# A change to a kernel

A Trainium2 kernel in Tile. Each change is traced through the code before it is run; then its result is given, and at the end why.

## The inputs

From the reference program:

~~~python
D_MODEL = 1024
BATCH = 1
SEQ = 256
DEPTH = 2
GRID_W = 64
CTX_LEN = 256
N_MIXERS = 2
N_EVEN = (DEPTH + 1) // 2
N_ODD = DEPTH // 2
CHUNK = 128
A_WIDTH = D_MODEL
A_GROUPS = 16
A_GROUP_CH = A_WIDTH // A_GROUPS
HEAD_DIM = 64
N_Q_HEADS = D_MODEL // HEAD_DIM
N_KV_HEADS = 4
Q_PER_KV = N_Q_HEADS // N_KV_HEADS
QKV_WIDTH = (N_Q_HEADS + 2 * N_KV_HEADS) * HEAD_DIM
WINDOW = 128
BLOCK = 128
ROPE_BASE = 10000.0
D_FF = (7 * D_MODEL) // 2
N_EXPERTS = 8
TOP_K = 2
EPS = 1e-6
NEG_INF = -1e30
kernel_name = 'hybrid_chunkmlp_swa_moe_dit'
_first_inputs = setup_inputs
_narrow_inputs = setup_inputs
~~~

The reference program's inputs, by name, type and shape:

~~~text
x: float32 [1, 256, 1024]
c: float32 [1, 1024]
ctx: float32 [1, 256, 1024]
c_ctx: float32 [1024]
ada_w: float32 [2, 1024, 6144]
ada_b: float32 [2, 6144]
norm_g: float32 [2, 2, 1024]
final_g: float32 [1024]
a_w_in: float32 [1, 1024, 2048]
a_v_g: float32 [1, 1024]
a_v_b: float32 [1, 1024]
a_w_s: float32 [1, 16, 128, 128]
a_b_s: float32 [1, 16, 128]
a_w_out: float32 [1, 1024, 1024]
b_w_qkv: float32 [1, 1024, 1536]
b_sink: float32 [1, 16]
b_w_out: float32 [1, 1024, 1024]
ffn_w_gate: float32 [1, 1024, 3584]
ffn_w_up: float32 [1, 1024, 3584]
ffn_w_down: float32 [1, 3584, 1024]
moe_w_router: float32 [1, 1024, 8]
moe_w_gate: float32 [1, 8, 1024, 3584]
moe_w_up: float32 [1, 8, 1024, 3584]
moe_w_down: float32 [1, 8, 3584, 1024]
~~~

## The kernel

This version passes the check below. Parts that the changes do not touch are left out, as marked.

~~~python
import numpy as np
import concourse.bass as bass
import concourse.tile as tile
from concourse import mybir
import concourse._compat as _compat
def _quiet(msg, *args, **kwargs):
    pass
_compat.warn_once_per_call_stack = _quiet
_compat.log.warn_once_per_call_stack = _quiet
F32 = mybir.dt.float32
F32R = mybir.dt.float32r
I32 = mybir.dt.int32
AF = mybir.ActivationFunctionType
OP = mybir.AluOpType
AX = mybir.AxisListType
PSUM = bass.MemoryType.PSUM
P = 128
D = 1024
# ... lines 19 to 29 left out
UNIT = 2048
# ... lines 31 to 48 left out
CYCLE = ('xgb0', 'xgb1', 'wsx', 'wst5', 'hc', 'wst2', 'wst4', 'yh', 'wst', 'wst', 'wst', 'wd', 'wd', 'wd', 'side0', 'wst3',
# ... lines 50 to 52 left out
ORDER = ('at', 'xgb0', 'xgb1', 'wsx', 'wst5', 'hc', 'wst2', 'wst4', 'yh')
PLACE = ('xgb', 'wst2', 'wst4', 'wst5', 'sg', 'at', 'yh')
# ... lines 55 to 66 left out
LEAVE = {'yh': 70, 'side1': 40}
GY = 2
TMM = (3,)
MODES = "SLSMMSMS"
# ... lines 71 to 73 left out
SLOTRANK = [-1] + [sum(MODES[1:].count(x) for x in "SML"[:"SML".index(m)]) + MODES[1:s + 1].count(m) - 1
                   for s, m in enumerate(MODES) if s]
CST = {}
def constants():
# ... lines 78 to 80 left out
    def add(name, a):
        nonlocal off
        a = np.asarray(a, np.float32).reshape(P, -1)
        CST[name] = (off, off + a.shape[1])
        off += a.shape[1]
# ... lines 86 to 93 left out
    for m, (n, k) in PARTS.items():
        add("place" + m, i[:, None] % n + n * np.arange(k)[None, :])
# ... lines 96 to 115 left out
def body(tc, nc, I, out, dbg=None):
# ... lines 117 to 119 left out
    V, A, PE = nc.vector, nc.scalar, nc.tensor
    from contextlib import ExitStack
    top = ExitStack()
    with top:
        con = top.enter_context(pool(name="con", bufs=1))
        psp = top.enter_context(pool(name="psum", bufs=1, space=PSUM))
        wst = top.enter_context(pool(name="wst", bufs=3))
# ... lines 127 to 130 left out
        def s2t(dt=F32):
            return ph.tile([P, 512], dt, name="s2", bufs=S2)
        def wtile():
            return ph.tile([P, UNIT], F32R, name="w", bufs=4)
        def wpair():
            return [wtile() for _ in range(2)]
# ... lines 137 to 140 left out
        def split(hi, lo, src):
            A.copy(hi, src)
            V.tensor_sub(lo, src, hi)
        def load_unit(src, shape):
            return fill(wst.tile([P, UNIT], F32, name="wst", bufs=3), src, shape)
        def view(t, shape):
            return t[:, :shape[0] * shape[1]].rearrange("p (a b) -> p a b", b=shape[1])
        def fill(t, src, shape):
            v = view(t, shape)
            cur["dma"] = nc.sync.dma_start(v, src).ins
            return v
        def weights(src, shape, load, pair, pieces):
            v = load(src, shape)
            hi, lo = (view(t, shape) for t in pair())
            size = shape[0] * shape[1] // pieces
            m = size // shape[1]
            for a in range(0, shape[0], max(m, 1)):
                w = min(shape[1], size)
                for b in range(0, shape[1], w):
                    x = [t[:, a:a + max(m, 1), b:b + w] for t in (hi, lo, v)]
                    if "late" in cur:
                        cur["late"].append(x)
                    else:
                        split(*x)
            return hi, lo
# ... lines 166 to 169 left out
        def some(parts, n):
            for x in parts[:n]:
                split(*x)
            del parts[:n]
        class Stream:
            def __init__(self, units, load=load_unit, pair=wpair, pieces=4):
                self.units = list(units)
                self.how = load, pair
                self.pieces = pieces
                self.ready = []
            def prepare(self, pair):
                src, shape, *pieces = self.units.pop(0)
                self.ready.append(weights(src, shape, self.how[0], pair, pieces[0] if pieces else self.pieces))
# ... lines 183 to 190 left out
        def by_rows(W, r0, k, c0, n):
            return W[r0:r0 + k * P, c0:c0 + n].rearrange("(k p) n -> p k n", p=P), (k, n)
# ... lines 193 to 206 left out
        cst2 = hp.tile([P, CONST.shape[1] - SHORT], F32, name="cst2")
# ... lines 208 to 214 left out
        cc = s2t()[0:32, :P]
# ... lines 216 to 219 left out
        vec = s2t()[:, :P]
# ... lines 221 to 227 left out
        def later_inputs():
# ... lines 229 to 234 left out
            V.tensor_copy(maskr[:, 0, :], C("mask0"))
            V.tensor_copy(maskr[:, 1, :], C("mask1"))
        def C(name):
            a, b = CST[name]
            return cst[:, a:b] if b <= SHORT else cst2[:, a - SHORT:b - SHORT]
        ident = C("ident")
        ones = C("ones")
        epst = con.tile([P, 2], F32, name="epst")
        V.memset(epst, EPS)
        hxt = ph.tile([P, UNIT], F32, name="hx", bufs=1)
        hx = [hxt[:, i * UNIT // 2:(i + 1) * UNIT // 2].rearrange("p (d t) -> p d t", d=4) for i in range(2)]
# ... lines 246 to 249 left out
        warm = s2t()
# ... lines 251 to 258 left out
        cs = s2t()[0:32, :P]
# ... lines 260 to 289 left out
        firsts = [t[:, i * UNIT:(i + 1) * UNIT] for t in (bp.tile([P, SLOT], F32, name="b16", bufs=NB) for _ in range(2))
                  for i in range(2)][:NFIRST]
        def dense_load(src, shape):
            return fill(firsts.pop(0), src, shape) if firsts else load_unit(src, shape)
# ... lines 294 to 298 left out
        def rpow(out_, in_):
            nc.gpsimd.tensor_tensor(out_, in_, half[:, :in_.shape[-1]], op=OP.pow)
        def squares(c):
            A.activation(vv[:, c, :], xtok[c], AF.Square, accum_out=r0[:, 0, c:c + 1])
        def first_scale(i):
# ... lines 304 to 306 left out
            dg = s2t()
# ... lines 308 to 324 left out
        def diagonals(column, m):
            dg = s2t()
# ... lines 327 to 329 left out
        def ada_first():
            sv = I["ada_w"][0].rearrange("(k p) (m d c) -> p k m d c", p=P, m=6, d=DT)
            for d in range(DT):
                t = wst.tile([P, UNIT], F32, name="wst")
# ... lines 334 to 341 left out
                ev = s2t()
# ... lines 343 to 354 left out
        def ada(l, cg):
            ps = mm_ps()
            for k in range(DT):
                u = load_unit(I["ada_w"][l, k * P:(k + 1) * P, cg * UNIT:(cg + 1) * UNIT].unsqueeze(1), (1, UNIT))
# ... lines 359 to 363 left out
            ev = s2t()
# ... lines 365 to 374 left out
            if n is not None:
# ... lines 376 to 379 left out
        def ada_sum(l, pairs):
# ... lines 381 to 388 left out
            def finish(ps, b0):
                ev = s2t()
# ... lines 391 to 400 left out
                if n is not None:
# ... lines 402 to 409 left out
            for pair in pairs:
                for w in range(2):
                    acc_ = [s2t() for _ in range(2)]
                    for kh in range(2):
                        u = load_unit(*by_rows(I["ada_w"][l], 512 * kh, 4, 1024 * pair + 512 * w, 512))
# ... lines 415 to 424 left out
                    def sums(pair=pair, w=w, acc_=acc_):
                        if w == 0:
                            waiting[pair] = mm_ps()
                        total(waiting[pair], w, acc_)
                        if w == 1:
                            todo.append((n + ADB, lambda: finish(waiting.pop(pair), 8 * pair)))
# ... lines 431 to 445 left out
        def stat(d, h):
            if d == 0:
                if h not in nst:
                    t = s2t()
# ... lines 450 to 452 left out
            sq = s2t()[:, :256]
# ... lines 454 to 469 left out
        def rnorm(h, r):
            dg = s2t()
# ... lines 472 to 478 left out
        def modulated(l, n, d, h, rb):
            tmp = s2t()
            V.tensor_mul(tmp[:, :256], hT(d, h), rb)
            hn = s2t()[:, :256]
            A.activation(hn, tmp[:, :256], AF.Identity, bias=mod(l, 3 * n, d, h), scale=G[l][n][:, d, h:h + 1])
            return hn
        def hn_tiles():
            return [slot(F32R, "p (d t) -> p d t", d=DT) for _ in range(2)]
        def norm_split(l, n, h, rb, hi, lo):
            for d in range(DT):
                split(hi[:, d, HS[h]], lo[:, d, HS[h]], modulated(l, n, d, h, rb))
        def residual(d, ps, l, i, h):
            V.scalar_tensor_tensor(hT(d, h), ps, mod(l, i, d, h), hT(d, h), op0=OP.mult, op1=OP.add)
        def project(hi, lo, evict, nfeed=0, look=1):
            ps = {}
            def mm(t, k):
# ... lines 495 to 497 left out
                mm3(ps[t], hi[:, k, ts], lo[:, k, ts], wh[:, k % 4, :], wl[:, k % 4, :], k == 0, k == DT - 1)
# ... lines 499 to 506 left out
        def project_heads(hi, lo, toks, evicts, after_k=lambda k: None):
            ps = {}
            def done(t):
                for i, evict in enumerate(evicts):
                    evict(t, ps[t][:, 256 * i:256 * i + 256])
            for kh in range(2):
# ... lines 513 to 515 left out
                for k, t in [(k, t) for t in toks for k in ks] if split_last else [(k, t) for k in ks for t in toks]:
# ... lines 517 to 519 left out
                    mm3(ps[t], hi[:, k, ts], lo[:, k, ts], u[0][:, k % 4, :], u[1][:, k % 4, :], k == 0, k == DT - 1)
# ... lines 521 to 527 left out
        def slot_pair():
            t = bp.tile([P, SLOT], F32R, name="b16", bufs=NB)
            return t[:, :UNIT], t[:, UNIT:2 * UNIT]
        Win, Wo, Wq, Wp = I["a_w_in"][0], I["a_w_out"][0], I["b_w_qkv"][0], I["b_w_out"][0]
        Wg, Wu, Wd = I["ffn_w_gate"][0], I["ffn_w_up"][0], I["ffn_w_down"][0]
        plan = [by_rows(Win, 512 * kh, 4, c0, 512) for c0 in (1024, 1536, 0, 512) for kh in range(2)]
# ... lines 534 to 539 left out
        plan += [by_rows(Wq, 512 * kh, 4, c0, 512) for c0 in (0, 1024) for kh in range(2)]
        plan += [by_rows(Wq, 0, 8, c0, 256) for c0 in (512, 768)]
        plan += [by_rows(Wp, 0, 8, 256 * b, 256) for b in range(4)]
        taken = {"n": 0}
        def dense_pair():
            i = taken["n"]
            taken["n"] += 1
            if SIDE[0] <= i < SIDE[1] and i % 3 == SIDE[2]:
                t = ph.tile([P, 4096], F32R, name="side", bufs=1)
                return t[:, :UNIT], t[:, UNIT:]
            return wpair()
        stream = Stream(plan, load=dense_load, pair=dense_pair)
        DENSE = 1
        hn_hi, hn_lo = hn_tiles()
        vs_hi, vs_lo = (slot(F32R, "p (t c) -> p t c", t=4) for _ in range(2))
        ut = side_slot(F32, "p (t c) -> p t c", t=4)
        first = ada_first()
        def first_norm(d, h):
            t = s2t()
# ... lines 559 to 561 left out
            split(hn_hi[:, d, HS[h]], hn_lo[:, d, HS[h]], hn)
        def first_project(evict):
# ... lines 564 to 581 left out
            for o, *arg in BEGIN.split():
# ... lines 583 to 597 left out
        vgv = wst.tile([P, UNIT], F32, name="wst")
# ... lines 599 to 609 left out
        for t in range(4):
# ... lines 611 to 613 left out
            split(vs_hi[:, t, :], vs_lo[:, t, :], vv[:, t, :])
# ... lines 615 to 618 left out
        for b in range(4):
# ... lines 620 to 622 left out
            split(wsT_hi[:, 4 * b:4 * b + 4, :], wsT_lo[:, 4 * b:4 * b + 4, :], pt.rearrange("p (g q) -> p g q", g=4))
# ... lines 624 to 633 left out
        def gated(d):
# ... lines 635 to 637 left out
            split(us_hi[:, d, :], us_lo[:, d, :], pt)
# ... lines 639 to 648 left out
        def out_proj(a, l, i, both, hooks, nfeed=0, each=None):
            full = slice(0, T) if both else HS[0]
            hs = (0, 1) if both else (0,)
# ... lines 652 to 655 left out
            def done(ps, d, h):
                residual(d, ps[:, HS[h]], l, i, h)
                stat(d, h)
                if each is not None:
                    each(d)
            ahead_ = 2 if both else 1
            for b in range(2):
                u = stream.take(ahead_)
                feed(nfeed)
                ps = [mm_ps() for _ in range(2)]
# ... lines 666 to 668 left out
                for d2 in range(2):
                    for h in hs:
                        done(ps[d2], 2 * b + d2, h)
            u = []
            ps = [mm_ps() for _ in range(4)]
            for h in hs:
                for d in range(4, DT):
# ... lines 676 to 684 left out
                    if h == hs[-1] and d - 4 in hooks:
# ... lines 686 to 730 left out
        for g in range(7):
# ... lines 732 to 736 left out
            def evict(which, f, ps):
                if which == "g":
                    sg[f] = s2t()
                    A.activation(sg[f], ps, AF.Silu)
                else:
                    V.tensor_mul(sg[f], sg[f], ps)
                    split(a[:, 0, f, :], a[:, 1, f, :], sg[f])
            for which in ("g", "u"):
                if g == 0 and which == "g":
                    u = []
                    ps = []
                    for fh in range(2):
                        u.append(stream.take(TK[fh]))
                        ps += [mm_ps() for _ in range(2)]
# ... lines 751 to 772 left out
            if prev is not None:
# ... lines 774 to 784 left out
        def rope(ps, c, nh):
            w = nh * 64
            t1 = s2t()
            t2 = s2t()
            co = C("cos")[:, c * 64:c * 64 + 64]
            si = C("sin")[:, c * 64:c * 64 + 64]
# ... lines 791 to 801 left out
        def k_evict(t, ps):
            k = rope(ps, t, NKV) if t < 2 else ps
            kk = k.rearrange("p (h e) -> p h e", e=64)
            ks = [s2t(F32R).rearrange("p (h a e) -> p h a e", h=NKV, a=2) for _ in range(2)]
# ... lines 806 to 820 left out
        def q_evict(kvh):
            def f(t, ps):
                q = rope(ps, t, 4).rearrange("p (h e) -> p h e", e=64)
                qs = s2t(F32R).rearrange("p (h a e) -> p h a e", h=4, a=2)
# ... lines 825 to 831 left out
        def scores(b, g):
            kvh, qc = batches[b]
            if g == 0:
                if b % 2:
                    t = ph.tile([P, UNIT], F32, name="w", bufs=4)
                    pp[b] = [t[:, 512 * h4:512 * h4 + 512] for h4 in range(4)]
                else:
                    pp[b] = [s2t() for h4 in range(4)]
# ... lines 840 to 851 left out
            hs = slice(4 * kvh + 2 * g, 4 * kvh + 2 * g + 2)
            V.scalar_tensor_tensor(mx[:, 2, :], mx[:, 0, :], 0.125, nsink[:, hs], op0=OP.mult, op1=OP.min)
            V.tensor_add(mx[:, 3, :], sinkb[:, hs], mx[:, 2, :])
# ... lines 855 to 879 left out
        def values(b):
# ... lines 881 to 888 left out
            split(oT[:, 0, 2 * kvh:2 * kvh + 2, qs_], oT[:, 1, 2 * kvh:2 * kvh + 2, qs_],
# ... lines 890 to 914 left out
        for o, *arg in ATTEND.split():
            ops[o](*map(int, arg))
        b16.__exit__(None, None, None)
        moe = pool(name="moe", bufs=1, reuse_waits="tile")
# ... lines 919 to 921 left out
        class Expert:
            def __init__(self, mode, col, arrays, e=None):
                self.mode, self.col, self.arrays, self.e = mode, col, arrays, e
                self.ya = None
            def slice(self, which, r0, k, c0, n, long=False):
                W = I["moe_w_" + which][0]
                rows_ = "(p k)" if long else "(k p)"
                if self.e is not None:
                    return W[self.e][r0:r0 + k * P, c0:c0 + n].rearrange(f"{rows_} n -> p k n", p=P)
                w = W[bass.ds(slot_expert(self.col), 1), r0:r0 + k * P, c0:c0 + n]
# ... lines 932 to 934 left out
            def long(self, w):
                return self.mode != "M" or w == 2048
        def slot_expert(s):
            if not ids:
                regs = nc.values_load_multi_w_load_instructions(ordi[0:1, 0:NE], engines=[mybir.EngineType.SP],
                                                                min_val=0, max_val=NE - 1)[1]
                ids.update(enumerate(regs))
            return ids[s]
        def expert_units(exs):
            last = None
            for ex in exs:
                c0 = 0
                for w in CH[ex.mode]:
                    k = max(2 * 1024 // w, 1)
                    for which in ("gate", "up"):
                        for r0 in range(0, D, k * P):
                            yield ex, (which, r0, k, c0, w), (k, w)
                    if last is not None:
                        yield from down_units(*last)
                    last = ex, c0, w
                    c0 += w
            yield from down_units(*last)
        def down_units(ex, c0, w):
            for r0 in range(c0, c0 + w, 2 * P):
                yield ex, ("down", r0, 2, 0, D, ex.long(w)), (2, D)
        SIZES = {"xgb": 2 * UNIT, "sg": 1536}
        def fill_half(t, i, src, shape):
            k, n = shape
            v = view(t, shape)
# ... lines 964 to 967 left out
        def in_halves(v):
            k = v.shape[1] // 2
            return [v[:, :k], v[:, k:]]
        order = [Expert(m, s, None, None if s else 0) for s, m in enumerate(MODES)]
        first_units = list(expert_units(order))
        units = list(first_units)
        early = {n: mp.tile([P, SIZES.get(n, UNIT)], F32, name=n, bufs=1) for n in PLACE}
        early["xgb0"], early["xgb1"] = early["xgb"][:, :UNIT], early["xgb"][:, UNIT:]
        early["hc"] = ph.tile([P, UNIT], F32, name="hc", bufs=1)
        early["wsx"] = ph.tile([P, UNIT], F32, name="wsx", bufs=1)
        def source(u):
            ex, what, shape = u
            return ex.slice(*what), shape
        loaded = [fill(early[n], *source(u)) for n, u in zip(ORDER, first_units)]
        last_early = cur["dma"]
        count = {"load": 0, "pair": 0}
        BUFS = {"wst": 3, "wst3": 1, "wd": NHALF - 2}
        def stages():
            i = len(loaded)
            split_ends = max((j for j, u in enumerate(units) if u[0].mode == "L"), default=0)
# ... lines 988 to 1001 left out
        def stage_load(n, u, behind_):
            src, shape = source(u)
            with tc.issue_after(last_early) if behind_ else ExitStack():
                if n in early:
                    return fill(early[n], src, shape)
                p = {"wst": wst, "wst3": cur.get("wst3"), "wd": mp}[n]
                return fill(p.tile([P, UNIT], F32, name=n, bufs=BUFS[n]), src, shape)
        class Halves:
            def __init__(self, units):
                self.units = list(units)
                self.ready = []
                self.raw = None
            def half(self):
                if self.raw is None:
                    u = self.units.pop(0)
                    v = moe_load(u)
                    if u[0].mode != "L":
# ... lines 1019 to 1025 left out
                i = count["pair"]
                count["pair"] += 1
                t = wtile() if i % NHALF >= NHALF - 2 else mp.tile([P, UNIT], F32R, name="wd", bufs=NHALF - 2)
                size = k // 2 * n
                hi, lo = (t[:, j * size:(j + 1) * size].rearrange("p (a b) -> p a b", b=n) for j in range(2))
                split(hi, lo, src)
                self.ready.append((hi, lo))
# ... lines 1033 to 1035 left out
            def take(self):
                self.ahead(2)
                r = [self.ready.pop(0) for _ in range(2)]
# ... lines 1039 to 1042 left out
        def row(u, k):
            m = u[0][0].shape[1]
# ... lines 1045 to 1048 left out
        ws = s2t()[:, :DT * NE].rearrange("p (k e) -> p k e", k=DT)
# ... lines 1050 to 1057 left out
        acct = {(c, h): s2t() for c in range(2) for h in range(2)}
# ... lines 1059 to 1087 left out
        early["side0"], early["side1"] = side[:, :UNIT], side[:, UNIT:]
        sums = early["side1"].rearrange("p (c d) -> p c d", c=2)
        for n in ("wx", "wy"):
            early[n] = ph.tile([P, UNIT], F32, name="w", bufs=4)
        early["hx"] = hxt
        fills = FILLS.split()
# ... lines 1094 to 1106 left out
        low = C("lower").rearrange("p (a b) -> p a b", a=NE).unsqueeze(1).to_broadcast([P, 2, NE, NE])
        other = lg.unsqueeze(2).to_broadcast([P, 2, NE, NE])
        mine = lg.unsqueeze(3).to_broadcast([P, 2, NE, NE])
        ta = s2t()[:, :4 * NE * NE].rearrange("p (c a b) -> p c a b", c=2, a=NE)
# ... lines 1111 to 1115 left out
        before, tied = ta[:, :, :, NE:], ta[:, :, :, :NE]
        V.tensor_tensor(tied, other, mine, op=OP.is_equal)
        V.tensor_tensor(before, other, mine, op=OP.is_gt)
        V.tensor_mul(tied, tied, low)
        V.tensor_reduce(rank, ta, axis=AX.X, op=OP.add)
        V.tensor_scalar(sel, rank, 1.5, None, op0=OP.is_lt)
        V.scalar_tensor_tensor(selr, rank, 1.5, rt.unsqueeze(2).to_broadcast([P, 2, NE]), op0=OP.is_lt, op1=OP.mult)
        g2ps = [mm_ps() for _ in range(2)]
# ... lines 1124 to 1130 left out
        PE.matmul(pp_[:, 0:16], C("before"), sel.rearrange("p c e -> p (c e)"), start=True, stop=False)
# ... lines 1132 to 1137 left out
        slots = con.tile([P, 4, 2, NE], F32, name="slots")
        def gating():
# ... lines 1140 to 1155 left out
            low = C("lower").rearrange("p (a b) -> p a b", a=NE)
            tb = s2t()[:, :2 * NE * (NE - 1)].rearrange("p (a b) -> p a b", a=NE)
# ... lines 1158 to 1160 left out
            V.tensor_tensor(tied, theirs, own, op=OP.is_equal)
# ... lines 1162 to 1167 left out
            V.tensor_tensor(M, ranks.unsqueeze(1).to_broadcast([P, NE, NE]),
                            C("slotrank").unsqueeze(2).to_broadcast([P, NE, NE]), op=OP.is_equal)
            tm = s2t().rearrange("p (a s e) -> p a s e", a=NE, s=NE)
# ... lines 1171 to 1174 left out
            t = s2t()
            t1, t2 = (t[:, i * 64:i * 64 + 64].rearrange("p (a b) -> p a b", a=NE) for i in range(2))
            o = t[:, 128:128 + NE]
            V.tensor_tensor(t1, M, C("iota")[:, :NE].unsqueeze(1).to_broadcast([P, NE, NE]), op=OP.mult)
            V.tensor_reduce(o, t1, axis=AX.X, op=OP.add)
            V.tensor_copy(ordi, o)
            V.tensor_tensor(t2, M.rearrange("p s e -> p e s"), C("slotcap").unsqueeze(1).to_broadcast([P, NE, NE]), op=OP.mult)
# ... lines 1182 to 1188 left out
        def one_hot(oh, ex, value, n=P):
            for c in range(2):
                V.tensor_scalar(oh[:, c, :], C("iota")[:, :n], ex.arrays[0][:, c, ex.col:ex.col + 1],
                                ex.arrays[value][:, c, ex.col:ex.col + 1], op0=OP.is_equal, op1=OP.mult)
        def group(ex):
            for g in GROUPED:
                if ex.e is None and ex.col in g:
                    return [order[s] for s in g]
            return [ex]
        def gather(ex, first=False):
            if ex.mode != "L":
                yield from gather_raw(group(ex), first)
                return
            oh = s2t()[:, :2 * P].rearrange("p (c s) -> p c s", c=2)
            one_hot(oh, ex, 2)
            for _ in range(GY):
                yield
            xg = wtile().rearrange("p (i d s) -> p i d s", i=2, d=DT)
            ex.xg = xg
            n = 2 if first else 4
            held = []
            for d0 in range(0, DT, n):
                tmp = s2t()[:, :n * P]
                ps = mm_ps() if first and d0 % 4 else tp_ps()
                for a in range(n):
                    for c in range(2):
                        h, d = divmod(d0 + a, 4)
                        PE.matmul(ps[:, a * P:(a + 1) * P], acct[c, h][:, d * P:(d + 1) * P], oh[:, c, :],
                                  start=(c == 0), stop=(c == 1))
                yield
                for a in range(n):
                    dst, src, g, b = tmp[:, a * P:(a + 1) * P], ps[:, a * P:(a + 1) * P], G[1][1][:, d0 + a, 0:1], mod(1, 3, d0 + a, 0)
                    if first and a:
                        V.tensor_scalar(dst, src, g, b, op0=OP.mult, op1=OP.add)
                    else:
                        A.activation(dst, src, AF.Identity, bias=b, scale=g)
                tmp = tmp.rearrange("p (d s) -> p d s", s=P)
                A.copy(xg[:, 0, d0:d0 + n, :], tmp)
                held.append((d0, tmp))
                if not first or d0:
                    low(xg, *held.pop(0))
                yield
            if first:
                low(xg, *held.pop(0))
                moe_stream.ahead(NHALF)
        def low(xg, d0, tmp):
            n = tmp.shape[1]
            V.tensor_sub(xg[:, 1, d0:d0 + n, :], tmp, xg[:, 0, d0:d0 + n, :])
        def gather_raw(exs, first=False):
            ns = [SLOTCAP[ex.col] for ex in exs]
            n = sum(ns)
            spans = [slice(sum(ns[:i]), sum(ns[:i + 1])) for i in range(len(ns))]
            oh = s2t()[:, :2 * n].rearrange("p (c s) -> p c s", c=2)
            for ex, s in zip(exs, spans):
                one_hot(oh[:, :, s], ex, 2, SLOTCAP[ex.col])
            for _ in range(GY):
                yield
            t = ph.tile([P, UNIT], F32, name="w", bufs=4)
            xg = t[:, :DT * n].rearrange("p (d s) -> p d s", d=DT)
            for ex, s in zip(exs, spans):
                ex.tile = t
                ex.xg = xg[:, :, s]
            per = min(512 // n, 4)
            for d0 in range(0, DT, per):
                ps = tp_ps()
                k = min(per, DT - d0)
                for d in range(d0, d0 + k):
                    for c in range(2):
                        h, i = divmod(d, 4)
                        PE.matmul(ps[:, (d - d0) * n:(d - d0 + 1) * n], acct[c, h][:, i * P:(i + 1) * P], oh[:, c, :],
                                  start=(c == 0), stop=(c == 1))
                yield
                scaled_rows(xg, ps, d0, k, n, first)
            if first:
                moe_stream.ahead(NHALF)
        def back_raw(ex):
            dg = s2t()[:, :2 * P].rearrange("p (c t) -> p c t", c=2)
            for c in range(2):
                V.tensor_scalar(dg[:, c, :], ident, ex.arrays[0][:, c, ex.col:ex.col + 1], None, op0=OP.mult)
            for _ in range(GY):
                yield
            pt = tp_ps()[:, :2 * P]
# ... lines 1271 to 1279 stand in the diff
                if first and d % 2 == 0:
                    V.tensor_scalar(dst, src, g, b, op0=OP.mult, op1=OP.add)
                else:
                    A.activation(dst, src, AF.Identity, bias=b, scale=g)
        def gather_back(ex):
            if ex.mode != "L":
                yield from back_raw(ex)
                return
            oh = s2t(F32R)[:, :2 * P].rearrange("p (c s) -> p c s", c=2)
            one_hot(oh, ex, 1)
            for _ in range(GY):
                yield
            ex.oht = s2t(F32R)[:, :2 * P]
            pt = tp_ps(F32R)
            for c in range(2):
                PE.transpose(pt[:, c * P:(c + 1) * P], oh[:, c, :], identr)
            yield
            A.copy(ex.oht, pt[:, :2 * P].bitcast(F32))
            ex.gs = con.tile([P, 1], F32, name="gs", bufs=2)
            pg = tp_ps()
            for c in range(2):
                PE.matmul(pg[:, :NE], oh[:, c, :].bitcast(F32), ex.arrays[3][:, c, :], start=(c == 0), stop=(c == 1))
            yield
            V.tensor_copy(ex.gs, pg[:, ex.col:ex.col + 1])
        RB = {}
        for ex in order:
            ex.arrays = [(slots if ex.col else routed)[:, i] for i in range(4)]
        for _ in gather(order[0], True):
            pass
        route.close()
        extras = []
        def unit():
            while extras:
                try:
                    next(extras[0])
                    break
                except StopIteration:
                    extras.pop(0)
            return moe_stream.take()
        def raw_banks(ex, w):
            n, k = PARTS[ex.mode]
            size = D * n // P
            per = 512 // size
            banks = [mm_ps() for _ in range(-(-k // per))]
            place = [(banks[t // per], size * (t % per), t % per == 0, t % per == per - 1 or t == k - 1) for t in range(k)]
            hw = w * n // P
            views = [b.rearrange("p (t x) -> p t x", x=size)[:, :min(per, k - per * i), :hw] for i, b in enumerate(banks)]
            return place, views
        def subs(ex, w):
            if ex.mode == "S":
                return [(c, min(1024, w - c)) for c in range(0, w, 1024)]
            return [(0, w)]
        def pieces(ex, w):
            n, k = PARTS[ex.mode]
            return [(t, c, v, v * n // P) for c, v in subs(ex, w) for t in range(k)]
        def columns(place, xs, wrow, n, start, stop):
            w = wrow.shape[-1] * n // P
            for (ps, c0, first, last), x in zip(place, xs):
                for g in range(P // n):
                    PE.matmul(ps[n * g:n * g + n, c0:c0 + w], x, wrow[:, w * g:w * g + w],
                              start=start and first, stop=stop and last)
        def gate_up(ex, w, steps=()):
            per = max(2 * 1024 // w, 1)
            raw = ex.mode != "L"
            if raw:
                n, nt = PARTS[ex.mode]
                parts = pieces(ex, w)
                banks = [mm_ps() for _ in parts]
                ps = [b[:, :hw] for b, (_, _, _, hw) in zip(banks, parts)]
            else:
                ps = [mm_ps() for _ in range(w // 512)]
            steps = list(steps)
            units_left = DT // per
            for k0 in range(0, DT, per):
                for _ in range(-(-len(steps) // units_left)):
                    steps.pop(0)()
                units_left -= 1
                u = unit()
                for k in range(k0, k0 + per):
                    start, stop = k == 0, k == DT - 1
                    if raw:
                        r = raw_row(u, k - k0)
                        for b, (t, c, v, _) in zip(banks, parts):
# ... lines 1363 to 1365 left out
                    for c in range(w // 512):
                        cs_ = slice(512 * c, 512 * c + 512)
                        mm3(ps[c], ex.xg[:, 0, k, :], ex.xg[:, 1, k, :], wh[:, cs_], wl[:, cs_], start, stop)
            return ps
        def transposed_rows(ex, w):
            a = RB["sg"]
            def block_of(c0, f):
                if not ex.long(w):
                    return a[:, c0 + f * P:c0 + (f + 1) * P]
                f0 = c0 + f // 2 * 2 * P
                return a[:, f0:f0 + 2 * P].rearrange("p (i two) -> p two i", two=2)[:, f % 2, :]
            if RB.get("at of") != (ex.mode == "L"):
                RB["at of"] = ex.mode == "L"
                RB["at"] = mp.tile([P, UNIT], F32R if ex.mode == "L" else F32, name="at", bufs=1)
            if ex.mode == "L":
                at = RB["at"].rearrange("p (i f s) -> p i f s", i=2, s=P)
                def block(b):
                    pt = tp_ps()
                    for f in range(4):
                        PE.transpose(pt[:, f * P:f * P + P], block_of(512 * b, f), ident)
                    split(at[:, 0, 4 * b:4 * b + 4, :], at[:, 1, 4 * b:4 * b + 4, :], pt.rearrange("p (f s) -> p f s", f=4))
                return [lambda b=b: block(b) for b in range(w // 512)], at
            n, k = PARTS[ex.mode]
            blocks = [(i, t, c, f, hw // P) for i, (t, c, _, hw) in enumerate(pieces(ex, w)) for f in range(hw // P)]
            at = {}
            flat = RB["at"]
            def some_blocks(b0):
                pt = tp_ps()
                bs = blocks[b0:b0 + 4]
                dst = flat[:, b0 * P:(b0 + len(bs)) * P]
                for i, (p, t, c, f, nb) in enumerate(bs):
                    PE.transpose(pt[:, i * P:i * P + P], block_of(512 * p, f), ident)
                    x = dst[:, i * P:i * P + P].rearrange("p (h s) -> p h s", s=n)
                    for h in range(P // n):
                        at[t, c // P + nb * h + f] = x[:, h, :]
                A.copy(dst, pt[:, :len(bs) * P])
            return [lambda b=b: some_blocks(b) for b in range(0, len(blocks), 4)], at
        def down(ex, j, w, at):
            nf = w // P
            raw = ex.mode != "L"
            if raw:
                n, nt = PARTS[ex.mode]
            if ex.ya is None:
                if raw:
                    ex.place, ex.ya = raw_banks(ex, D)
                else:
                    ex.ya = [mm_ps() for _ in range(2)]
            for f in range(nf):
                if f % 2 == 0:
                    u = unit()
                start, stop = (j, f) == (0, 0), (j, f) == (len(CH[ex.mode]) - 1, nf - 1)
                if raw:
                    columns(ex.place, [at[t, f] for t in range(nt)], raw_row(u, f % 2), n, start, stop)
                    continue
                wh, wl = row(u, f % 2)
                for c in range(2):
                    cs_ = slice(512 * c, 512 * c + 512)
                    mm3(ex.ya[c], at[:, 0, f, :], at[:, 1, f, :], wh[:, cs_], wl[:, cs_], start, stop)
        def scaled(ex):
            if ex.mode == "L":
                ys = [s2t() for _ in range(2)]
                for c, y in enumerate(ys):
                    V.scalar_tensor_tensor(y, ex.ya[c], ex.gs, g2row[:, 512 * c:512 * c + 512], op0=OP.mult, op1=OP.mult)
                return ys
            n, k = PARTS[ex.mode]
            size = D * n // P
            per = 512 // size
            tiles = [s2t() for _ in range(-(-k // per))]
            ys = [tiles[i // per][:, size * (i % per):size * (i % per) + size] for i in range(k)]
            for (ps, c0, _, _), y in zip(ex.place, ys):
                if ex is order[-1]:
                    V.tensor_mul(y, ps[:, c0:c0 + size], RB["halves"])
                    break
                for q in range(P // n):
                    hs = slice(n * q, n * q + n)
                    if n == 64:
                        V.tensor_mul(y[hs, :], ps[hs, :], g2row[hs, size * q:size * q + size])
                if n < 64:
                    V.tensor_mul(y, ps[:, c0:c0 + size], g2quarter)
            return ys
# ... lines 1446 to 1457 stand in the diff
                scattered(ps, ex, y, c)
                yield
            for q in range(4):
                for c in range(2):
                    x = sums[:, c, 256 * q:256 * q + 256]
                    gated_add(ex, x, x, ps[q][:, 256 * c:256 * c + 256], c)
                if q % 2:
                    yield
        def gated_add(ex, dst, x, y, c):
            V.scalar_tensor_tensor(dst, y, ex.arrays[3][:, c, ex.col:ex.col + 1], x, op0=OP.mult, op1=OP.add)
        def combine(ex, initial):
            y = scaled(ex)
            def steps():
                if ex.mode == "L":
                    for h in range(2):
                        split(RB["yh"][:, h, 0], RB["yh"][:, h, 1], y[h])
# ... lines 1474 to 1479 stand in the diff
                    return
                for a in range(2):
                    ps = [tp_ps(), mm_ps()]
                    if ex.mode != "L":
                        scattered(ps, ex, y, a)
                    else:
                        for c in range(2):
                            for i in range(2):
                                PE.matmul(ps[c], ex.oht[:, c * P:(c + 1) * P], RB["yh"][:, a, i], start=(i == 0), stop=(i == 1))
                    yield
                    for b in range(2):
                        c, h = (a, b) if ex.mode != "L" else (b, a)
                        x = acct[c, h] if initial else acc(c, h)
                        if ex.mode != "L":
                            gated_add(ex, acc(c, h), x, ps[b], c)
                        else:
                            V.tensor_add(acc(c, h), x, ps[b])
                    yield
            extras.append(steps())
        def broadcast_row(dst, column):
            for m in range(2):
                dg = diagonals(column, m)
                yield
                yield
                pb = tp_ps()
                PE.matmul(pb, ones, dg, start=True, stop=True)
                yield
                V.tensor_copy(dst[:, 512 * m:512 * m + 512], pb)
        def output_tiles():
            t = ph.tile([P, UNIT], F32, name="w", bufs=4)
            RB["fg"], RB["junk"] = t[:, :D], t[:, D:]
            pt = tp_ps()
            PE.transpose(pt[:, 0:DT], fgrow, ident[0:DT, 0:DT])
            yield
            fgT = con.tile([P, DT], F32, name="fgT")
            V.tensor_copy(fgT, pt[:, 0:DT])
            yield from broadcast_row(RB["fg"], lambda d: fgT[:, d:d + 1])
            RB["out"] = ph.tile([P, 2, D], F32, name="w", bufs=4)
            RB["fs"] = con.tile([P, 2, 8], F32, name="fs")
            RB["halves"] = RB["out"][:, 1, 512:]
            for h in range(2):
                hs = slice(64 * h, 64 * h + 64)
                A.copy(RB["halves"][hs, :], g2row[hs, 512 * h:512 * h + 512])
        def normalized(c, each=lambda h: None):
            fs = RB["fs"]
            for h in range(2):
                each(h)
                A.activation(RB["junk"][:, 512 * c:512 * c + 512], acc(c, h), AF.Square, scale=D ** -0.5, accum_out=fs[:, c, h:h + 1])
        def rooted(c):
            fs = RB["fs"]
            V.tensor_scalar(fs[:, c, 5:6], fs[:, c, 0:1], fs[:, c, 1:2], EPS, op0=OP.add, op1=OP.add)
            rpow(fs[:, c, 7:8], fs[:, c, 5:6])
        def output():
            fs, o = RB["fs"], RB["out"]
            for c in range(2):
                if c == 0:
                    rooted(0)
                for h in range(2):
                    hs = slice(512 * h, 512 * h + 512)
                    V.tensor_mul(o[:, c, hs], acc(c, h), RB["fg"][:, hs])
                    if (c, h) == (0, 1):
                        rooted(1)
            for c in range(2):
                for h in range(2):
                    hs = slice(512 * h, 512 * h + 512)
                    if c == 1 and h == 0:
                        V.tensor_scalar(o[:, c, hs], o[:, c, hs], fs[:, c, 7:8], None, op0=OP.mult)
                    else:
                        A.activation(o[:, c, hs], o[:, c, hs], AF.Copy, scale=fs[:, c, 7:8])
                    nc.sync.dma_start(out[0, c * P:(c + 1) * P, hs], o[:, c, hs])
        def chunk(ex, j, w, pend):
            steps, at = transposed_rows(pend[0], pend[2]) if pend is not None else ((), None)
            ps = gate_up(ex, w, steps)
            if "sg" not in RB:
                RB["sg"] = mp.tile([P, 1536], F32, name="sg", bufs=1)
            a = [RB["sg"][:, 512 * i:512 * i + p.shape[-1]] for i, p in enumerate(ps)]
            for x, p in zip(a, ps):
                A.activation(x, p, AF.Silu)
            ps = gate_up(ex, w)
            for x, p in zip(a, ps):
                V.tensor_mul(x, x, p)
# ... lines 1561 to 1567 stand in the diff
            pend = None
            for i, ex in enumerate(exs):
                for j, w in enumerate(CH[ex.mode]):
                    if j == 1:
                        extras.append(gather_back(ex))
                        if i == NE - 1 and ex is order[-1]:
                            extras.append(output_tiles())
                    if j == (2 if ex.mode == "L" else 1) and i + 1 < len(exs) and exs[i + 1] is group(exs[i + 1])[0]:
                        extras.append(gather(exs[i + 1]))
                    chunk(ex, j, w, pend)
                    pend = ex, j, w
            steps, at = transposed_rows(ex, w)
            for step in steps:
                step()
            down(*pend, at)
        g2quarter = con.tile([P, 256], F32, name="g2quarter")
        with tc.manual_schedule(engines=MOE):
            extras.append(gating())
            for q in range(4):
                A.copy(g2quarter[32 * q:32 * q + 32, :], g2row[32 * q:32 * q + 32, 256 * q:256 * q + 256])
            run(order)
            ex = order[-1]
            y = scaled(ex)
            ps = {(c, h): tp_ps() if h else mm_ps() for c in range(2) for h in range(2)}
            for c in range(2):
                scattered([ps[c, h] for h in range(2)], ex, y, c)
            for c in range(2):
                normalized(c, lambda h: gated_add(ex, acc(c, h), acc(c, h), ps[c, h], c))
            output()
        over = nc.values_load(mosti[0:1, 0:1], min_val=0, max_val=1)
        with tc.If(over > 0):
            cur["rest"] = True
            past = con.tile([P, 2, NE], F32, name="past")
            V.tensor_sub(past, pos, capE.unsqueeze(1).to_broadcast([P, 2, NE]))
            rest = [Expert("L", e, [past, sel, selr, gates], e) for e in range(NE)]
            moe_stream.units = list(expert_units(rest))
            with tc.manual_schedule(engines=MOE):
                for _ in gather(rest[0]):
                    pass
                run(rest)
                combine(rest[-1], False)
                extras.append(output_tiles())
                while extras:
                    for _ in extras.pop(0):
                        pass
                for c in range(2):
                    normalized(c)
                output()
        extra.__exit__(None, None, None)
        moe.__exit__(None, None, None)
_INS = ["x", "c", "ctx", "c_ctx", "ada_w", "ada_b", "norm_g", "final_g", "a_w_in", "a_v_g", "a_v_b", "a_w_s", "a_b_s",
        "a_w_out", "b_w_qkv", "b_sink", "b_w_out", "ffn_w_gate", "ffn_w_up", "ffn_w_down", "moe_w_router", "moe_w_gate",
        "moe_w_up", "moe_w_down"]
def kernel(**inputs):
    import concourse.bacc as _bacc
    from concourse.bass_utils import run_bass_kernel_spmd as _run
    nc = _bacc.Bacc("TRN2", target_bir_lowering=False, num_devices=1, dynamic_dma_scratch_size=1024)
    arrays = {f"in_{n}_dram": np.ascontiguousarray(inputs[n]) for n in _INS}
    arrays["in_consts_dram"] = CONST
    I = {n: nc.dram_tensor(f"in_{n}_dram", arrays[f"in_{n}_dram"].shape, F32, kind="ExternalInput").ap()
         for n in _INS + ["consts"]}
    out = nc.dram_tensor("out_0_dram", (1, 256, D), F32, kind="ExternalOutput").ap()
    with tile.TileContext(nc) as tc:
        body(tc, nc, I, out)
    r = _run(nc, [arrays], core_ids=[0])
    return r.results[0]["out_0_dram"]
~~~

## The check

Each version is built for the chip and then run in the instruction-level simulator with its race detector on. The run must end, and the outputs must be finite and agree with the reference within bounds. A version can fail by a data race, a semaphore race, a deadlock, NaN or inf, wrong values, a read of memory that it has not written, or a refusal by the build. The simulator fills memory that was never written with NaN and refuses most reads of bytes that still belong to an earlier tile. Tile gives a tile its slot at its first write; tiles of one tag take their slots in the order in which the code first writes them, while other ready work may be reordered; a deadlock over slots is found when the kernel is built.

## Change 1, to the kernel above

~~~diff
--- before.py
+++ after.py
@@ -1271,9 +1271,10 @@
             PE.matmul(pt, ones, dg.rearrange("p c t -> p (c t)"), start=True, stop=True)
             yield
             k = PARTS[ex.mode][1]
-            ex.oht = ex.tile[:, UNIT - 768:UNIT - 768 + 256 * k].rearrange("p (k t) -> p k t", k=k)
+            tiles = [s2t(F32R) for _ in range(-(-k // 2))]
+            ex.oht = [tiles[i // 2][:, 256 * (i % 2):256 * (i % 2) + 256] for i in range(k)]
             for i in range(k):
-                V.tensor_scalar(ex.oht[:, i, :], pt, C("place" + ex.mode)[:, i:i + 1], None, op0=OP.is_equal)
+                V.tensor_scalar(ex.oht[i], pt, C("place" + ex.mode)[:, i:i + 1], None, op0=OP.is_equal)
         def scaled_rows(xg, ps, d0, k, n, first):
             for d in range(k):
                 dst, src, g, b = xg[:, d0 + d, :], ps[:, d * n:(d + 1) * n], G[1][1][:, d0 + d, 0:1], mod(1, 3, d0 + d, 0)
@@ -1446,12 +1447,17 @@
         def scattered(ps, ex, ys, c):
             n = PARTS[ex.mode][0]
             per = 512 * P // (D * n)
-            for i, y in enumerate(ys):
+            terms = list(zip(ex.oht, ys))
+            if ex is order[-1]:
+                terms = [(o.bitcast(F32), y) for o, y in terms]
+            else:
+                terms = [(o, y) for o, pair in terms for y in pair]
+            for j, (o, y) in enumerate(terms):
                 for q in range(P // n):
                     hs = slice(n * q, n * q + n)
                     c0 = c % per * y.shape[-1]
-                    PE.matmul(ps[q][:, c0:c0 + y.shape[-1]], ex.oht[hs, i, c * P:(c + 1) * P], y[hs, :],
-                              start=(i == 0 and c0 == 0), stop=(i == len(ys) - 1 and c % per == per - 1))
+                    PE.matmul(ps[q][:, c0:c0 + y.shape[-1]], o[hs, c * P:(c + 1) * P], y[hs, :],
+                              start=(j == 0 and c0 == 0), stop=(j == len(terms) - 1 and c % per == per - 1))
         def quarters(ex, y):
             ps = [tp_ps() if q % 2 else mm_ps() for q in range(4)]
             for c in range(2):
@@ -1474,6 +1480,16 @@
                         yield
                 else:
                     yield
+                    size = y[0].shape[-1]
+                    if "yh" in RB:
+                        flat = RB["yh"].rearrange("p a b c -> p (a b c)")
+                        two = [flat[:, 1024 * i:1024 * i + 1024] for i in range(2)]
+                    else:
+                        two = [s2t(F32R) for _ in range(2)]
+                    for i, v in enumerate(y):
+                        hi, lo = (t[:, size * i:size * i + size] for t in two)
+                        split(hi, lo, v)
+                        y[i] = hi, lo
                     yield
                 if ex.mode == "M":
                     yield from quarters(ex, y)
@@ -1561,7 +1577,7 @@
             if pend is not None:
                 down(*pend, at)
                 if pend[1] == len(CH[pend[0].mode]) - 1:
-                    if "yh" not in RB:
+                    if "yh" not in RB and pend[0] is not order[0]:
                         RB["yh"] = mp.tile([P, 2, 2, 512], F32R, name="yh", bufs=1)
                     combine(pend[0], pend[0] is order[0])
         def run(exs):
~~~

### Trace

1. The hunks in order.
- `back_raw`: `ex.oht` moves from 768 columns of the F32 `w` tile (`ex.tile`) to F32R tiles of tag `s2`. It becomes a list of k slices, each [128, 256].
- `scattered`: operands become (oht, hi) and (oht, lo) pairs in F32R, with `start`/`stop` counted over `terms`. The last expert uses F32 bitcasts.
- `combine`: y is split into hi/lo in `RB["yh"]`, or in two `s2` tiles when that key is absent.
- `chunk`: `RB["yh"]` is no longer created when `order[0]` finishes.

2. Shapes by mode. `MODES = "SLSMMSMS"`, so order[0] is S, order[1] is L, and the last is S. `n == 64` in `scaled` gives size 512 and per 1. The old `UNIT - 768` for 256*k bounds k at 3. The `quarters` path uses four banks, so M has n = 32 and size 256. The `PARTS` line is left out. k = 1 for S fits `ps = [tp_ps(), mm_ps()]` and the `break` for the last expert. k = 3 for M fits the 768 columns.

3. `back_raw` trips. For S, ceil(1/2) = 1 tile and `ex.oht[0]` is columns 0:256. For M, 2 tiles: i=0 takes tile 0 at 0:256, i=1 takes tile 0 at 256:512, and i=2 takes tile 1 at 0:256. `pt` is `tp_ps()[:, :2 * P]`, 256 wide, and matches. Each slice gets a full 128-partition write from `V.tensor_scalar(ex.oht[i], pt, ...)`. It has one PSUM input and a [P,1] scalar in SBUF, and PSUM reads are legal for VectorE. No column that is read later stays unwritten.

4. Does anything still read the old oht bytes? `L` takes its own branch (`ex.oht = s2t(F32R)[:, :2 * P]`), which is only indexed as `ex.oht[:, c * P:...]` inside the L arm of `combine`. Raw experts reach only `scattered`, which zips the list. The `w` tile now only holds xg and is released sooner, which relaxes that tag.

5. Split destinations. For S, `size = 512`, i = 0: hi and lo take 0:512 of each half, fitting both a 512-column `s2` tile and a 1024-column view. For M, i = 0, 1, 2 take 0:256, 256:512, 512:768. That fits 1024 but would overrun an `s2` tile. Can M meet the `s2` arm? The key is made at the first completion other than order[0], which is L's, before every M. M always finds `"yh" in RB`.

6. Could order[0] find the key and write `yh` too early? Its generator is queued at the end of chunk(order[1], 0). `unit()` advances one step per weight unit through L's remaining chunks, about 26 to 34 units, since one expert is 14 + 14 + 14 units. It has few yields, so it runs before L's completion creates the key. If it ran late, the write would still be tracked by Tile.

7. Does the later `mp.tile(... name="yh")` change who owns the slot? Before, the first write was already in L's combine (`split(RB["yh"][:, h, 0], ...)`), and slots are given at first write. It is still L's combine. `LEAVE = {'yh': 70}` lies before the end of L's down units, near unit 84 to 100, and after order[0]'s combine near 58. Avoiding `yh` for order[0] is therefore what keeps the staged loads clear of it. The stage code itself is left out.

8. `y[i] = hi, lo` during `enumerate(y)` replaces the entry just visited, and the list object is the closure's own. `v` was fetched first. `size` is taken from `y[0]` before the loop. `split` issues `A.copy(hi, v)` then `V.tensor_sub(lo, v, hi)`. The lo write depends on hi across engines, and Tile emits that wait. Operands are SBUF and start at partition 0, so no different-quadrant pair arises.

9. `scattered` for S, middle expert, c = 0: terms are (o, hi), (o, lo). For j=0, q=0 writes `ps[0]` from partitions 0:64 with start True, and q=1 writes `ps[1]` from 64:128 with start True. j=1 accumulates and stops. For M, per = 2: c=0 gives c0=0, six terms, start only at j=0. c=1 gives c0=256 with start False throughout. The first start cleared the whole bank's bits, so columns 256:512 overwrite at j=0 and then add. Stop comes at j=5, c=1. The Trainium skill's PSUM page states this bit behaviour: clearing is per bank and quadrant, and clear bits mean overwrite.

10. Row tiles: does one bank receive two row tiles? Row slice q writes only `ps[q]`, in every j and c, so no bank gets two row tiles. The outputs span all 128 partitions, so F32R brings no column tile. The Trainium skill does not say that F32R forbids a 32-row contraction. A legality doubt remains, small.

11. Types. Non-last experts use an F32R oht with F32R hi/lo, all written by instructions whose output is F32R. For the last expert, `y = scaled(ex)` is passed directly and never split. `o.bitcast(F32)` pairs with F32 y, as `oh[:, c, :].bitcast(F32)` already does with `ex.arrays[3]`. Its single 512-column y gives one term, start and stop both at j=0. Zeros and ones are exact in F32R.

12. Accuracy: hi plus the rounded remainder keeps far more bits than one F32R value, and the other factor is 0 or 1. The L path adds its output in the same way. No routing decision follows. Values should stay within bounds.

13. Deadlock over `s2`. `acct` holds 4 tiles for the whole stage. order[0]'s combine adds oht 1, y 1 and `two` 2, making 8. M's combine adds oht 2 and y 2, making 8. The old peak visible here is L: 4 + oht 1 + y 2 = 7. A next `gather_back` is queued after the previous combine in the FIFO `extras`, so two oht sets do not coexist. `S2` is left out. Even attention batches take four pp tiles beside rope's t1, t2 and qs, and the FFN holds `sg` tiles. That suggests, without proving, at least 8.

14. Reuse of `yh` by consecutive experts: writes by ACT and DVE follow the previous expert's PE reads. This is an ordinary write-after-read on one tile, tracked by Tile, and it runs forward in the manual order. The `rest` branch is all L and finds the key already present.

15. Weighing. Indices, bits, types and tile lifetimes all close. The riskiest new access is order[0]'s split into two more `s2` tiles. It is closed in part by the FIFO drain (`next(extras[0])`) that frees older tiles, with `S2` unseen. The second risk is builder rules for F32R with short row tiles. The forecast is a pass, with deadlock over slots as the likeliest alternative.

Verdict before the run: it passes the check (chance of passing: 77 in 100).

### Result

The version passed the check.

## Why change 1 passed

A near version deadlocked:

~~~text
DeadlockException: Deadlock detected!
Tile yh_7757 (needed by I-7797, InstTensorCopy from kernel.py::142) is waiting for a slot of tag 'yh' (without tag= or offset=, a tile's tag is its name) of pool 'moe' (bufs=1); all of that tag's slots are held by yh_6718.
Tile wst_8119 (needed by I-8120, InstDMACopy from kernel.py::150) is waiting for a slot of tag 'wst' (without tag= or offset=, a tile's tag is its name) of pool 'wst' (bufs=3); all of that tag's slots are held by wst_7802, wst_7828, wst_7850.
If the tiles on a line above must be live at the same time, raise bufs= for their tag or give some of them another tag.
  line 1646, in kernel: with tile.TileContext(nc) as tc:
~~~

From that version to this one:

~~~diff
--- before.py
+++ after.py
@@ -1578,5 +1578,5 @@
                 down(*pend, at)
                 if pend[1] == len(CH[pend[0].mode]) - 1:
-                    if "yh" not in RB:
+                    if "yh" not in RB and pend[0] is not order[0]:
                         RB["yh"] = mp.tile([P, 2, 2, 512], F32R, name="yh", bufs=1)
                     combine(pend[0], pend[0] is order[0])
~~~

The weak point is ownership of tag `yh`, which has one slot in the pool with `bufs=1`. The slot starts with the staging tile in `early`, which holds raw weight units; `LEAVE = {'yh': 70}` suggests that it serves staged loads well into the run, though the code that reads it is left out. Tile gives a new tile its slot at its first write.

Before the change only the L arm wrote `RB["yh"]`, so creating the key when `order[0]` finished claimed nothing until L's combine. The change makes S and M experts split into it too. In the near version `order[0]`, an S expert, found the key and issued `A.copy(hi, src)` into a second `yh` tile. The message shows that copy: `yh_7757`, needed by I-7797, an InstTensorCopy, waits while `yh_6718` holds the slot. A weight load, I-8120, waits for `wst` as well. Likely the staging tile's last use sits behind the waiting copy in the manual order, which closes the cycle.

`and pend[0] is not order[0]` keeps the key absent for that expert. Its combine takes `two = [s2t(F32R) for _ in range(2)]`, where size 512 fits exactly. The first write to the new `yh` returns to L's combine, and every M expert finds the 1024-column halves that its three 256-column pieces need. The deciding rule, a slot at first write with one slot per tag, comes from the check's text and the message.

The trace in hindsight. The forecast was right. Steps 6 and 7 decided it: they saw that `order[0]` must not write the new `yh` while staged loads still use the old one, which is the near version's deadlock. The unit counts in steps 6 and 7 ("14 + 14 + 14", "near unit 84 to 100", "near 58") rest on `CH` and the stage code, both left out, so they are estimates. Step 13 guessed at `S2`; the pass settles that the two extra `s2` tiles fit without deadlock. It also settles for the build and simulator the doubt in step 10 about F32R with 32-row slices; a run on the chip is not run.

To carry over. When a change makes an earlier stage write a tile whose tag has one slot, check whether the tag's previous tile still has uses that come after that write in a manual schedule. Look at the first write, not at the `tile()` call.
